# A change to a kernel

A Trainium2 kernel in Tile. Each change is traced through the code before it is run; then its result is given, and at the end why.

## The inputs

From the reference program:

~~~python
D_MODEL = 1024
BATCH = 1
SEQ = 1024
DEPTH = 2
MIX_W = D_MODEL
SSD_HEAD_DIM = 64
SSD_INNER = MIX_W // 2
SSD_HEADS = SSD_INNER // SSD_HEAD_DIM
SSD_GROUPS = 2
SSD_HPG = SSD_HEADS // SSD_GROUPS
SSD_STATE = 128
SSD_CONV_K = 4
SSD_CHUNK = 256
SSD_CONV_CH = SSD_INNER + 2 * SSD_GROUPS * SSD_STATE
SSD_PROJ_W = SSD_INNER + SSD_CONV_CH + SSD_HEADS
POOL_W = MIX_W // 4
POOL_WINDOWS = (2, 4, 8, 16)
POOL_GROUPS = len(POOL_WINDOWS)
POOL_CH = POOL_W // POOL_GROUPS
ATT_HEAD_DIM = 64
ATT_W = MIX_W - SSD_INNER - POOL_W
ATT_HEADS = ATT_W // ATT_HEAD_DIM
ATT_PATTERNS = ((128, 1), (512, 4), (2048, 16))
ATT_BLOCK = 128
ROT_DIM = ATT_HEAD_DIM // 4
ROPE_THETA = 500000.0
IN_W = SSD_PROJ_W + POOL_W + 3 * ATT_W
FFN_DIM = 2816
FFN_CONV_K = 3
NORM_EPS = 1e-6
kernel_name = "hybrid_ssd_pool_dilated_attn_trunk"
F32 = jnp.float32
_drawn_inputs = setup_inputs
def setup_inputs(seed: int = 0) -> dict:
    key = jax.random.key(seed)
    ks = jax.random.split(key, 24)
    nrm = lambda k, shape, scale: jax.random.normal(k, shape, F32) * scale
    dt = jnp.exp(jax.random.uniform(ks[9], (DEPTH, SSD_HEADS), F32) * (math.log(0.1) - math.log(0.001))
                 + math.log(0.001))
    return {
        "x": nrm(ks[0], (BATCH, SEQ, D_MODEL), 1.0),
        "c": nrm(ks[1], (BATCH, D_MODEL), 1.0),
        "positions": (jax.random.randint(ks[2], (BATCH, 1), 0, 1024, jnp.int32)
                      + jnp.arange(SEQ, dtype=jnp.int32)[None, :]),
        "ada_w": nrm(ks[3], (DEPTH, D_MODEL, 6 * D_MODEL), 0.5 * D_MODEL ** -0.5),
        "ada_b": nrm(ks[4], (DEPTH, 6 * D_MODEL), 0.02),
        "norm1_g": 1.0 + nrm(ks[5], (DEPTH, D_MODEL), 0.02),
        "w_in": nrm(ks[6], (DEPTH, D_MODEL, IN_W), D_MODEL ** -0.5),
        "ssd_conv_w": nrm(ks[7], (DEPTH, SSD_CONV_K, SSD_CONV_CH), SSD_CONV_K ** -0.5),
        "ssd_conv_b": nrm(ks[8], (DEPTH, SSD_CONV_CH), 0.02),
        "ssd_dt_bias": dt + jnp.log(-jnp.expm1(-dt)),
        "ssd_a_log": jnp.log(jax.random.uniform(ks[10], (DEPTH, SSD_HEADS), F32, 1.0, 16.0)),
        "ssd_d": 1.0 + nrm(ks[11], (DEPTH, SSD_HEADS), 0.02),
        "ssd_norm_g": 1.0 + nrm(ks[12], (DEPTH, SSD_INNER), 0.02),
        "pool_w": nrm(ks[13], (DEPTH, POOL_GROUPS, POOL_CH, POOL_CH), POOL_CH ** -0.5),
        "pool_scale": 1.0 + nrm(ks[14], (DEPTH, POOL_W), 0.02),
        "w_out": nrm(ks[15], (DEPTH, MIX_W, D_MODEL), MIX_W ** -0.5),
        "norm2_g": 1.0 + nrm(ks[16], (DEPTH, D_MODEL), 0.02),
        "ffn_up": nrm(ks[17], (DEPTH, D_MODEL, 2 * FFN_DIM), D_MODEL ** -0.5),
        "ffn_conv_w": nrm(ks[18], (DEPTH, FFN_CONV_K, 2 * FFN_DIM), FFN_CONV_K ** -0.5),
        "ffn_conv_b": nrm(ks[19], (DEPTH, 2 * FFN_DIM), 0.02),
        "ffn_down": nrm(ks[20], (DEPTH, FFN_DIM, D_MODEL), FFN_DIM ** -0.5),
        "final_g": 1.0 + nrm(ks[21], (D_MODEL,), 0.02),
    }
def setup_inputs(seed=0):
    import zlib
    import numpy as np
    out = dict(_drawn_inputs(seed))
    spreads = {}
    factors = {'norm1_g': 5.718,
     'ssd_conv_b': 29.745,
     'ssd_d': 64.0,
     'ssd_norm_g': 48.961,
     'pool_scale': 8.0,
     'norm2_g': 6.903,
     'ffn_conv_b': 7.22,
     'final_g': 7.428}
    for name, (base, spread) in spreads.items():
        noise = np.random.default_rng([zlib.crc32(name.encode()), seed]).standard_normal(out[name].shape)
        drawn = base * np.exp(spread * noise) if base else spread * noise
        out[name] = __import__('jax').numpy.asarray(drawn.astype(out[name].dtype))
    for name, factor in factors.items():
        out[name] = (out[name] * factor).astype(out[name].dtype)
    return out
~~~

## The kernel

This version passes the check below. Parts that the changes do not touch are left out, as marked.

~~~python
import math
from contextlib import ExitStack
import concourse.bass as bass
import concourse.tile as tile
from concourse import mybir
from concourse._compat import with_exitstack
F32 = mybir.dt.float32
F32R = mybir.dt.float32r
I32 = mybir.dt.int32
AF = mybir.ActivationFunctionType
ALU = mybir.AluOpType
PSUM = bass.MemoryType.PSUM
T = 1024
D = 1024
L = 2
EPS = 1e-6
NFF = 22
GROUPS = (4, 4, 4, 4, 2, 4)
ORDER = ("a1 A1 B0 a1 A1 C0 a3 A1 a2 A2 X0 A2 a3 A1 a1 X1 A1 a2 b1 z0 b2 s1 A1 B1 A1 b1 s1 b2 s1 A1 s1 b2 z1 "
         "s1 A1 b1 s3 b4 C1 A2 s1 A1 X3 A1 X2 A3 u0 m1 t1 A2 m1 t1 A1 t1 u1 A1 z2 p0 p1 o t1 z3 t2 x q1 t2 y "
         "q3 n1 v0 q3 n1 q1 v1")
START = "x0 x1 c0 h0 w0 S0 S1 C0 R0 R1 H0 X0 M0 c1 h1 w1 C1 H1 N1"
WP4 = 8 * 132
RING = ("ex",) * 6 + ("pm", "pt") * 2 + ("xd", "bc", "th") * 2
CUTS = ((0, 512, 1024), (0, 512, 1024), (0, 512, 768, 1024))
_COLS = [("n1g", 8), ("n2g", 8), ("adab", 48), ("cw", 32), ("cb", 8), ("sng", 4), ("psc", 2),
         ("dsk", 4), ("dtb", 8), ("alog", 8)]
_OFF = {}
# ... lines 29 to 32 left out
NPAR = _n
CH_B = (4, 8)
CH_C = (5, 9)
CH_XS = (6, 7, 10, 11)
CH_Z = (12, 13, 14, 15)
CH_U = (16, 17)
@with_exitstack
def tile_trunk(ctx, tc, xT_d, c_d, ck_d, adas_d, pos_d, par_d, pff_d, fg_d, adaw_d, win_d, wv_d, poolw_d, wout_d, up_d, down2_d, down_d,
# ... lines 41 to 45 left out
    const = ctx.enter_context(tc.tile_pool(name="const", bufs=1))
    hp = ctx.enter_context(tc.tile_pool(name="hp", bufs=16))
    iop = ctx.enter_context(tc.tile_pool(name="iop", bufs=16))
    p4p = ctx.enter_context(tc.tile_pool(name="p4p", bufs=3))
    p2p = ctx.enter_context(tc.tile_pool(name="p2p", bufs=3))
    rawp = ctx.enter_context(tc.tile_pool(name="rawp", bufs=2))
    whp = ctx.enter_context(tc.tile_pool(name="whp", bufs=4))
    wlp = ctx.enter_context(tc.tile_pool(name="wlp", bufs=4))
    smp = ctx.enter_context(tc.tile_pool(name="smp", bufs=2))
    psA = ctx.enter_context(tc.tile_pool(name="psA", bufs=2, space=PSUM))
    psB = ctx.enter_context(tc.tile_pool(name="psB", bufs=4, space=PSUM))
    drp = ctx.enter_context(tc.tile_pool(name="drp", bufs=1, space=bass.MemoryType.DRAM))
    nosync = mybir.DependencyInfo(mybir.DependencyClass.NoSync, mybir.DependencyReason.DATA)
    def after(ins, dep, info=nosync):
        if dep is not None:
            tc.add_manual_dep(ins.ins, dep.ins.name, info, reason="order of the phases")
        return ins
    def ht(name):
        return hp.tile([128, T], F32R, tag="h", name=name)
    def io(name, dt=F32):
        return iop.tile([128, T], dt, tag="io", name=name)
    def p4(name, dt=F32, n=T):
        return p4p.tile([128, WP4], dt, tag="p4", name=name)[:, 0:n]
    def p2(name, tag, bufs):
        return p2p.tile([128, 512], F32, tag=tag, name=name, bufs=bufs)
    def pa(name):
        return psA.tile([128, T], F32, tag="pa", name=name)
    def pb(name, tag):
        return psB.tile([128, 512], F32, tag=tag, name=name, bufs=2 if tag == "ps" else 1)
    def sm(name, n, tag=None, bufs=None):
        return smp.tile([128, n], F32, tag=tag or name, name=name, bufs=bufs or 1)
    HALF = (slice(0, 512), slice(512, 1024))
    PARTS = [[slice(a, b) for a, b in zip(p, p[1:])] for p in CUTS]
    ident = const.tile([128, 128], F32, name="ident")
    tri = const.tile([128, 128], F32, name="tri")
    ones = const.tile([128, 128], F32, name="ones")
    neg = const.tile([128, 512], F32, name="neg")
    crow = const.tile([128, 40], F32, name="crow")
    fg = const.tile([128, 8], F32, name="fg")
    eps = const.tile([128, 1], F32, name="eps")
    cact = const.tile([128, D], F32, name="cact")
    ccol = const.tile([128, 8], F32, name="ccol")
    par = [const.tile([128, NPAR], F32, name=f"par{l}") for l in range(L)]
    mod = [const.tile([128, 48], F32, name=f"mod{l}") for l in range(L)]
    mod2 = const.tile([128, 8], F32, name="mod2")
    acol = [const.tile([128, 16], F32, name=f"acol{l}") for l in range(L)]
# ... lines 92 to 97 left out
    def P(l, key, i=0, n=1):
        o = _OFF[key] + i
        return par[l][:, o:o + n]
# ... lines 101 to 103 left out
    def ada_col(l, j, take=None):
        for i in range(2):
            r = take("araw") if take else rawp.tile([128, 528], F32, tag="raw", name="araw")[:, 0:512]
            nc.sync.dma_start(r, adaw_d[l, j, :, HALF[i]])
            dve.scalar_tensor_tensor(r, r, 1.0, cact[:, HALF[i]], ALU.mult, ALU.mult,
                                     accum_out=mod[l][:, j:j + 1] if i == 0 else mod2[:, j % 8:j % 8 + 1])
        if j % 8 == 7:
            s = slice(j - 7, j + 1)
            dve.tensor_tensor(mod[l][:, s], mod[l][:, s], mod2, op=ALU.add)
            ada_fin(l, j // 8, 0, 8)
    def ada_fin(l, part, k, n):
        s = slice(part * 8 + k, part * 8 + k + n)
        dve.tensor_tensor(mod[l][:, s], mod[l][:, s], P(l, "adab", part * 8 + k, n), op=ALU.add)
        if part in (1, 4):
            w = (0 if part == 1 else 8) + k
            dve.scalar_tensor_tensor(acol[l][:, w:w + n], mod[l][:, s], 1.0,
                                     P(l, "n1g" if part == 1 else "n2g", k, n), ALU.add, ALU.mult)
    def wcast(raw, n):
        hi = whp.tile([128, 528], F32R, tag="wh", name="whi")
        lo = wlp.tile([128, 528], F32R, tag="wl", name="wlo")
        act.copy(hi[:, 0:n], raw)
        dve.tensor_tensor(lo[:, 0:n], raw, hi[:, 0:n].bitcast(F32), op=ALU.subtract)
        return hi, lo
    def wload(src, n):
        return [wcast(wraw(src[:, i * n:(i + 1) * n], n), n) for i in range(2)]
    def vweights(l):
        return wload(wv_d[l, 0], 528) + wload(wv_d[l, 1], 528)
    def table(dep):
        return after(nc.scalar.preload_act_table_set("natural_log_exp_and_others"), dep)
    def rstd_from(ss_ps, n, out, tmp, tab):
        after(act.activation(out, ss_ps, AF.Ln, bias=eps, scale=1.0 / n), tab)
        act.activation(out, out, AF.Exp, scale=-0.5)
        dve.scalar_tensor_tensor(tmp, out, -0.5 / n, out, ALU.mult, ALU.mult)
        dve.scalar_tensor_tensor(tmp, ss_ps, n * EPS, tmp, ALU.add, ALU.mult)
        dve.scalar_tensor_tensor(out, tmp, 1.5, out, ALU.add, ALU.mult)
    def square_add(acc, t, first, eng=dve):
        if first:
            return act.activation(acc, t, AF.Square)
        sq = p2("sq", "nh", 3)[:, 0:acc.shape[-1]]
        r = act.activation(sq, t, AF.Square)
        eng.tensor_tensor(acc, acc, sq, op=ALU.add)
        return r
    def rstd(acc, n, tab):
        w = acc.shape[-1]
        ps = pb("ssps", "pt")[:, 0:w]
        mm(ps, ones, acc, start=True, stop=True)
        rs = p2("rs", "nr", 2)[:, 0:w]
        rstd_from(ps, n, rs, acc, tab)
        return rs
    def rstd_begin(acc, n, tag, tab):
        nb = acc.shape[-1] // 128
        ps = pa("ssps")[:, 0:512] if tag == "pa" else pb("ssps", tag)
        for b in range(nb):
            mm(ps[:, b:b + 1], acc[:, b * 128:(b + 1) * 128], ones[:, 0:1], start=True, stop=True)
        r, t = sm("rcol", 4, bufs=2), sm("rtmp", 4, bufs=2)
        rstd_from(ps[:, 0:nb], n, r[:, 0:nb], t[:, 0:nb], tab)
        return ps, r, nb
    def rstd_spread(ps, r, nb):
        for b in range(nb):
            spread_last[0] = mm(ps[:, b * 128:(b + 1) * 128], r[:, b:b + 1].to_broadcast([128, 128]), ident, start=True, stop=True)
        return ps[:, 0:nb * 128]
    spread_last = [None]
    def modulate(l, which, k, hs, rs, hi, lo):
        t = p2("ht", "nh", 3)[:, 0:rs.shape[-1]]
        dve.scalar_tensor_tensor(t, x[k][:, hs], acol[l][:, which * 8 + k:which * 8 + k + 1], rs, ALU.mult, ALU.mult)
        j = (24 if which else 0) + k
        shc = mod[l][:, j:j + 1]
        act.activation(hi[k][:, hs], t, AF.Identity, bias=shc)
        dve.scalar_tensor_tensor(lo[k][:, hs], t, shc, hi[k][:, hs].bitcast(F32), ALU.add, ALU.subtract)
    def htiles(name):
        t = [(ht(f"{name}h"), ht(f"{name}l")) for _ in range(8)]
        return [a for a, _ in t], [b for _, b in t]
    def gemm(ps, w, hi, lo, s, kk):
        n = len(w)
        for i in range(n):
            (wh, wl), k = w[i], kk[i]
            mm(ps, wh, hi[k][:, s], start=i == 0, stop=False)
            mm(ps, wh, lo[k][:, s], start=False, stop=False)
            mm(ps, wl, hi[k][:, s], start=False, stop=i == n - 1)
    def cols(hi, lo, n):
        return [(hi[:, k * 128:(k + 1) * 128], lo[:, k * 128:(k + 1) * 128]) for k in range(n)]
    def chunk_w(src):
        return [w for hi, lo in wload(src, 512) for w in cols(hi, lo, 4)]
    def proj_half(w, ps, hi, lo, hf):
        gemm(ps[:, HALF[hf]], w, hi, lo, HALF[hf], range(8))
    def proj(src, hi, lo, name, begun=None):
        if begun:
            w, ps = begun
        else:
            w, ps = chunk_w(src), pa(name)
            proj_half(w, ps, hi, lo, 0)
        proj_half(w, ps, hi, lo, 1)
        return ps
    def wspare(raw, p4s):
        if p4s:
            t = p4("wkeep", F32R)
            hi, lo = t[:, 0:512], t[:, 512:1024]
        else:
            hi, lo = [p2p.tile([128, 512], F32R, tag="th", name="wkeep", bufs=2)[:] for _ in range(2)]
        act.copy(hi, raw)
        dve.tensor_tensor(lo, raw, hi.bitcast(F32), op=ALU.subtract)
        return cols(hi, lo, 4)
    def wraw(src, n):
        raw = rawp.tile([128, 528], F32, tag="raw", name="wraw")
        nc.sync.dma_start(raw[:, 0:n], src)
        return raw[:, 0:n]
# ... lines 210 to 213 left out
    def start(t):
# ... lines 215 to 217 left out
        if i == "x":
            for k in ks:
                x.append(io(f"x{k}"))
                nc.sync.dma_start(x[k], xT_d[k])
        elif i == "S":
# ... lines 223 to 229 left out
        elif i == "c":
            if n == 1:
                scr[n] = [p2("sraw", t, m) for t, m in (("nh", 3),) * 3 + (("pm", 2),) * 2 + (("pt", 2),) * 2 + (("th", 2),)]
            else:
                scr[n] = [r[:, s] for r in [io("sraw") for _ in ks] for s in HALF]
            for j, r in enumerate(scr[n]):
                nc.sync.dma_start(r, adas_d[n * 4 + j // 2, :, HALF[j % 2]])
        elif i == "h":
            shr[n] = [io("araw") for _ in ks]
            for k in ks:
                nc.sync.dma_start(shr[n][k % 4], adaw_d[0, k])
# ... lines 241 to 247 left out
        elif i == "C":
            row = pb("scrow", "ps")
            for j in range(8):
                mm(row[0:1], ccol[:, j:j + 1], scr[n][j], start=j == 0, stop=j == 7)
            rsb = p2("scr", "th", 2)
            act.copy(rsb[0:1], row[0:1])
            col = pb("sccol", "po")
            for j in range(4):
                mm(col[:, j:j + 1], rsb[0:1, j * 128:(j + 1) * 128], ones[0:1, 0:1], start=True, stop=True)
            act.copy(mod[0][:, 8 + n * 4:12 + n * 4], col[:, 0:4])
            ada_fin(0, 1, n * 4, 4)
        elif i == "R":
            if n == 0:
                rss.extend(rstd_begin(acc[:, HALF[hf]], D, ("pt", "pa")[hf], xtab) for hf in range(2))
            else:
                for hf in range(2):
# ... lines 264 to 267 left out
        elif i == "M":
            for k in ks:
                t = p4("xt")
                act.activation(t, x[k], AF.Identity, scale=acol[0][:, k:k + 1], bias=mod[0][:, k:k + 1])
                act.copy(hh[0][k], t)
                last = dve.tensor_tensor(hh[1][k], t, hh[0][k].bitcast(F32), op=ALU.subtract)
        else:
            for k in ks:
                t = p4("xt")
                shc = mod[0][:, k:k + 1]
                dve.scalar_tensor_tensor(t, x[k], acol[0][:, k:k + 1], rs, ALU.mult, ALU.mult)
                act.activation(hh[0][k], t, AF.Identity, bias=shc)
                last = dve.scalar_tensor_tensor(hh[1][k], t, shc, hh[0][k].bitcast(F32), ALU.add, ALU.subtract)
    last = xtab = None
    for t in START.split():
        start(t)
    nc.scalar.dma_start(crow, crow_d)
    posi = smp.tile([128, 64], I32, tag="dtsp", name="posi", bufs=1)
    nc.scalar.dma_start(posi, pos_d)
    trig_d = drp.tile([2, 8, 2, T], F32, name="trig_d")
    rope_d = drp.tile([128, T], F32, name="rope_d")
# ... lines 289 to 292 left out
    x_d = drp.tile([8, 128, T], F32, name="x_d")
    def rope_table(dep):
        trig = p2("trig", "pt", 2)[:, 0:192].rearrange("p (i t) -> p i t", i=3)
        ang = sm("ang", 64, tag="u1")
        kk_ = sm("angk", 64, tag="u2")
        rr = sm("angr", 64, tag="rc")
        after(dve.tensor_copy(ang, posi), last)
        dve.tensor_scalar(ang, ang, crow[:, 0:1], None, op0=ALU.mult)
        MAGIC = 1.5 * 2.0 ** 23
# ... lines 302 to 309 left out
        PI_ = 3.1415925
        dve.tensor_scalar(rr, rr, PI_, -PI_, op0=ALU.min, op1=ALU.max)
        after(act.activation(trig[:, 1, :], rr, AF.Sin), dep)
        dve.tensor_scalar(trig[:, 2, :], trig[:, 1, :], -1.0, None, op0=ALU.mult)
        dve.tensor_scalar(kk_, rr, math.pi / 2, -2 * math.pi, op0=ALU.is_gt, op1=ALU.mult)
# ... lines 315 to 319 left out
    def mixer_start(l, hi, lo, wv):
        vs = [io(f"V{i}")[:].rearrange("p (b n) -> p b n", n=256) for i in range(2)]
        return {"l": l, "h": (hi, lo), "w": wv, "V": vs, "dt": sm("dtt", 64)}
    def vproj(st, blocks, tags):
        tiles = []
        for t in tags:
# ... lines 326 to 328 left out
            else:
                tiles.append(pb("vps", t)[:, 0:264])
        hi, lo = st["h"]
        for k in range(8):
            wh, wl = st["w"][k // 2]
            o = (k % 2) * 264
            for ps, b in zip(tiles, blocks):
                hc = hi[k][:, b * 128:(b + 1) * 128]
                lc = lo[k][:, b * 128:(b + 1) * 128]
                mm(ps, hc, wh[:, o:o + 264], start=k == 0, stop=False)
                mm(ps, hc, wl[:, o:o + 264], start=False, stop=False)
                mm(ps, lc, wh[:, o:o + 264], start=False, stop=k == 7)
        for ps, b in zip(tiles, blocks):
            r = act.copy(st["V"][b // 4][:, b % 4, :], ps[:, 0:256])
            dve.tensor_tensor(st["dt"][:, b * 8:b * 8 + 8], ps[:, 256:264], P(st["l"], "dtb", 0, 8), op=ALU.add)
        return r
    def layer(l, hi, lo, end, st):
# ... lines 346 to 350 left out
        def qkproj(ch):
            ps = proj(win_d[l, ch], hi, lo, f"qk{ch}", st.get(ch))
            q = io(f"qk{ch}")
            act.copy(q, ps)
            qk[ch] = q
        def rope(j):
            R = p4("R")
            at = [(qk[2 * j + i][48:80], 32 * i) for i in range(2)]
            for t, p in at:
                nc.gpsimd.dma_start(R[p:p + 32], t)
                for i in range(2):
                    nc.gpsimd.dma_start(R[64 + p + i:96 + p:2], t[1 - i::2])
            dve.tensor_tensor(R, R, rt, op=ALU.mult)
            dve.tensor_tensor(R[0:64], R[0:64], R[64:128], op=ALU.add)
            for t, p in at:
                nc.gpsimd.dma_start(t, R[p:p + 32])
        if l == 0:
            st = mixer_start(l, hi, lo, wv0)
            rope_table(vproj(st, range(8), ("pa", "pa", "ps", "ps", "pt", "po")))
        rt = io("rt")
        if l == 0:
            for i in range(2):
# ... lines 373 to 380 left out
        if l > 0:
            vproj(st, range(4, 8), ("ps", "ps", "pt", "po"))
        Vr, dtt = st["V"], st["dt"]
        rope(0)
# ... lines 385 to 387 left out
        VX = io("VX")
        vx = VX[:].rearrange("p (r n) -> p r n", r=4)
        v_d = drp.tile([T, 256], F32, name=f"v_d{l}")
# ... lines 391 to 395 left out
        def vdiag(j):
            VY = io("VY")
            vy = VY[:].rearrange("p (i r n) -> p i r n", i=2, r=4)
            for hh in range(2):
                pr = slice(64 * hh, 64 * hh + 64)
                nc.gpsimd.memset(vy[pr, :, :, 64 - 64 * hh:128 - 64 * hh], 0.0)
                for i in range(2):
                    src = v_d[512 * i * (1 - hh):512 * i * (1 - hh) + 256].rearrange("(q r) n -> q r n", r=4)
                    c = (2 * j + hh) * 64
                    nc.scalar.dma_start(vy[pr, i, :, 64 * hh:64 * hh + 64], src[:, :, c:c + 64])
            return vy
# ... lines 407 to 420 left out
        na = sm("na", 8)
        after(act.activation(na, P(l, "alog", 0, 8), AF.Exp), e)
        da = sm("da", 64, tag="rc")
        dve.scalar_tensor_tensor(da[:].rearrange("p (b h) -> p b h", h=8), dtsp[:].rearrange("p (b h) -> p b h", h=8),
                                 -1.0, na[:].unsqueeze(1).to_broadcast([128, 8, 8]), ALU.mult, ALU.mult)
        aps = pb("acsps", "pt")
        mm(aps[:, 0:64], tri, da, start=True, stop=True)
        mm(aps[:, 64:128], ones, da, start=True, stop=True)
        acs = sm("acs", 64)
        dve.tensor_copy(acs, aps[:, 0:64])
# ... lines 431 to 436 left out
        acs_d = drp.tile([8, 2, 512], F32, name=f"acs_d{l}")
        for hf in range(2):
            tp = pb("acsTp", "pt")
            for c in range(4):
                nc.tensor.transpose(tp[0:8, c * 128:c * 128 + 128], acs3[:, hf * 4 + c, :], ident)
            at = p2("acsT", "th", 2)
            act.copy(at[0:8], tp[0:8])
            nc.gpsimd.dma_start(acs_d[hf * 4:hf * 4 + 4].rearrange("c g (h t) -> (g h) c t", h=4),
# ... lines 445 to 448 left out
        def stack(j):
            q, k = qk[2 * j], qk[2 * j + 1]
            qq = [io(f"qq{h}", F32R) for h in range(2)]
            kk = [io(f"kk{h}", F32R) for h in range(2)]
            ql = [io(f"ql{h}", F32R) for h in range(2)]
            rows = (slice(0, 64), slice(64, 128))
            for h in range(2):
# ... lines 456 to 463 left out
        def softmax(S, spans, stats, P):
            nm = sm("nm", 4, bufs=3)
            for c, (a, b, m, mx, ls) in enumerate(spans):
                dve.tensor_tensor_reduce(P[:, a:b], S[:, a:b], neg[:, m:m + b - a], 1.0, -3e38, ALU.add, ALU.max, mx)
            nv = nm[:, 0:len(spans)]
            dve.tensor_scalar(nv if len(stats.shape) == 2 else nv.rearrange("p (t h) -> p t h", h=2), stats, -0.125, None,
                              op0=ALU.mult)
            for c, (a, b, m, mx, ls) in enumerate(spans):
                act.activation(P[:, a:b], P[:, a:b], AF.Exp, bias=nm[:, c:c + 1], scale=0.125, accum_out=ls)
        def attention(j):
            qq, kk, ql = stack(j)
            vy = vdiag(j)
            OF, OT, OL = p4("OF", n=WP4), p4("OT", n=WP4), p4("OL", n=WP4)
# ... lines 477 to 482 left out
            for r in range(4):
                S = pb("S", "ps")
                P = p2("P", "pm", 2)
                spans = []
                for t, (o, n) in enumerate(((0, 64), (128, 192))):
                    for hh in range(2):
                        a = o + n * hh
                        mm(S[:, a:a + n], qc[hh][:, t, r, :], kc[hh][:, r, 0:n], start=True, stop=False)
                        mm(S[:, a:a + n], lc[hh][:, t, r, :], kc[hh][:, r, 0:n], start=False, stop=True)
                        spans.append((a, a + n, 256 + 64 * t, of[:, r, t, 128 + hh:129 + hh], of[:, r, t, 130 + hh:131 + hh]))
                softmax(S, spans, of[:, r, :, 128:130], P)
                tp = pb("PTp", "pt")
                for c, b in enumerate((0, 256, 128, 384)):
                    nc.tensor.transpose(tp[:, c * 128:c * 128 + 128], P[:, b:b + 128], ident)
                PT = p2("PT", "pt", 2)
                act.copy(PT, tp)
                O = pb("O", "po")
                mm(O[:, 0:128], PT[:, 0:128], vy[:, 0, r, :], start=True, stop=True)
                mm(O[:, 128:256], PT[:, 128:256], vy[:, 1, r, :], start=True, stop=False)
                for hh in range(2):
                    c = (2 * j + hh) * 64
                    mm(O[:, 128 + 64 * hh:192 + 64 * hh], PT[:, 256 + 128 * hh:384 + 128 * hh], vx[:, r, c:c + 64],
                       start=False, stop=hh == 1)
                act.copy(of[:, r, :, 0:128], O[:, 0:256].rearrange("p (t c) -> p t c", t=2))
                yield
            o_d = drp.tile([T, 132], F32, name=f"o_d{l}{j}")
# ... lines 509 to 511 left out
            for i in range(8):
                k0, n = max(i - 1, 0) * 128, min(i + 1, 2) * 128
                qs = slice(i * 128, i * 128 + 128)
                S = pb("S", "ps")
                P = p2("P", "pm", 2)
                spans = []
                for hh in range(2):
                    a = n * hh
                    mm(S[:, a:a + n], qq[hh][:, qs], kk[hh][:, k0:k0 + n], start=True, stop=False)
                    mm(S[:, a:a + n], ql[hh][:, qs], kk[hh][:, k0:k0 + n], start=False, stop=True)
                    spans.append((a, a + n, 256 - n, ol[:, i, 128 + hh:129 + hh], ol[:, i, 130 + hh:131 + hh]))
                softmax(S, spans, ol[:, i, 128:130], P)
                tp = pb("PTp", "pt")
                for c in range(2 * n // 128):
                    nc.tensor.transpose(tp[:, c * 128:c * 128 + 128], P[:, c * 128:c * 128 + 128], ident)
                PT = p2("PT", "pt", 2)
                act.copy(PT[:, 0:2 * n], tp[:, 0:2 * n])
                O = pb("O", "po")
# ... lines 530 to 538 left out
            M = sm("M", 16).rearrange("p (b h) -> p b h", h=2)
            W = sm("W", 32).rearrange("p (i b h) -> p i b h", i=2, h=2)
            Z = sm("Z", 32).rearrange("p (i b h) -> p i b h", i=2, h=2)
# ... lines 542 to 550 left out
            for i, o in enumerate(parts):
                dve.tensor_tensor(W[:, i], W[:, i], M, op=ALU.mult)
                ov = o[:, :, 0:128].rearrange("p b (h e) -> p b h e", h=2)
                dve.tensor_tensor(ov, ov, W[:, i].unsqueeze(3).to_broadcast([128, 8, 2, 64]), op=ALU.mult)
            oT[j] = io(f"oT{j}")
            for hf in range(2):
                bs = slice(4 * hf, 4 * hf + 4)
                dve.tensor_tensor(ol[:, bs, 0:128], ol[:, bs, 0:128], ot[:, bs, 0:128], op=ALU.add)
                tp = pb("oTp", "pt")
                for b in range(4):
                    nc.tensor.transpose(tp[:, b * 128:(b + 1) * 128], ol[:, 4 * hf + b, 0:128], ident)
                act.copy(oT[j][:, HALF[hf]], tp)
        def convsilu(ch, cc, name):
            ps = proj(win_d[l, ch], hi, lo, name)
            acc = io(name)
            act.activation(acc, ps, AF.Identity, bias=cwh[:, 32 + cc:33 + cc], scale=cwh[:, 24 + cc:25 + cc])
            for s in (1, 2, 3):
                w = cwh[:, (3 - s) * 8 + cc:(3 - s) * 8 + cc + 1]
                dve.scalar_tensor_tensor(acc[:, s:T], ps[:, 0:T - s], w, acc[:, s:T], ALU.mult, ALU.add)
            for hf in range(2):
                th = p2("th", "th", 2)
                act.activation(th, acc[:, HALF[hf]], AF.Tanh)
                dve.scalar_tensor_tensor(acc[:, HALF[hf]], th, 1.0, acc[:, HALF[hf]], ALU.add, ALU.mult)
            return acc
        def zsilu(j):
            ps = proj(win_d[l, CH_Z[j]], hi, lo, f"z{j}")
            z = io(f"z{j}")
            for hf in range(2):
                hs = HALF[hf]
                th = p2("th", "th", 2)
                act.activation(th, ps[:, hs], AF.Tanh, scale=0.5)
                dve.scalar_tensor_tensor(z[:, hs], th, 1.0, ps[:, hs], ALU.add, ALU.mult)
            return z
        def ssd_chunk(g, c, Bt, Ct, xs, H):
            cs = slice(c * 128, (c + 1) * 128)
            h4 = slice(g * 4, g * 4 + 4)
            pr = pb("pr", "ps")
            mm(pr[:, 0:128], Bt[:, cs], Ct[:, cs], start=True, stop=True)
            nc.tensor.transpose(pr[:, 128:256], Bt[:, cs], ident)
            for j in range(2):
                nc.tensor.transpose(pr[:, 256 + j * 128:384 + j * 128], xs[j][:, cs], ident)
            cb = smp.tile([128, 256], F32, tag="cb", name="cb", bufs=2)
            dve.tensor_tensor(cb[:, 0:128], pr[:, 0:128], tri, op=ALU.mult)
            act.copy(cb[:, 128:256], pr[:, 128:256])
            xd = smp.tile([128, 2, 4, 64], F32, tag="xd", name="xd", bufs=2)
            p4h = pr[:, 256:512].rearrange("p (h e) -> p h e", h=4)
            dve.tensor_tensor(xd[:, 0], p4h, dt3[:, c, h4].unsqueeze(2).to_broadcast([128, 4, 64]), op=ALU.mult)
            bc = smp.tile([128, 512], F32, tag="bc", name="bc", bufs=2)
            nc.gpsimd.dma_start(bc, acs_d[c, g:g + 1].to_broadcast([128, 512]))
            bc4 = bc[:].rearrange("p (j h n) -> p j h n", j=2, h=2)
            E = p2("E", "nr", 2)
            E3 = E[:, 0:256].rearrange("p (j n) -> p j n", j=2)
            Lm = p2("Lm", "nh", 3)
            L3 = Lm[:].rearrange("p (h n) -> p h n", h=4)
            for h in range(4):
                act.activation(L3[:, h], bc[:, h * 128:(h + 1) * 128], AF.Relu, scale=-1.0,
                               bias=acs[:, c * 8 + g * 4 + h:c * 8 + g * 4 + h + 1])
            if c > 0:
                for hh in range(2):
# ... lines 610 to 614 left out
            if c < 7:
                dve.tensor_tensor(xd[:, 1], xd[:, 0], ds3[:, c, h4].unsqueeze(2).to_broadcast([128, 4, 64]), op=ALU.mult)
                st = pb("st", "pt")
                mm(st[:, 0:256], cb[:, 128:256], xd[:, 1].rearrange("p h e -> p (h e)"), start=True, stop=True)
                Hn = smp.tile([128, 256], F32, tag="H", name=f"H{g}", bufs=2)
                if c == 0:
                    act.copy(Hn, st[:, 0:256])
                else:
# ... lines 623 to 625 left out
                    dve.tensor_tensor(Hn, Hn, st[:, 0:256], op=ALU.add)
            Yp = pb("Yp", "po")
            for h in range(4):
                p0 = 64 * (h % 2)
                mm(Yp[p0:p0 + 64, (h // 2) * 128:(h // 2) * 128 + 128], xd[:, 0, h, :],
                             Lm[:, h * 128:(h + 1) * 128], start=True, stop=True)
            if c > 0:
                for j in range(2):
                    mm(Yp[:, 256 + j * 128:384 + j * 128], H[:, j * 128:(j + 1) * 128], Ct[:, cs], start=True, stop=True)
            yo = Yp[:, 0:256]
            if c > 0:
# ... lines 637 to 643 left out
        def ssd_norm(g):
            Y = xs[2 * g:2 * g + 2]
            for j in range(2):
                dve.scalar_tensor_tensor(Y[j], Y[j], 0.5, z[g * 2 + j], ALU.mult, ALU.mult)
            for hf in range(2):
                hs = HALF[hf]
                acc = p2("acc", "nr", 2)[:]
                for j in range(2):
                    sq = square_add(acc, Y[j][:, hs], j == 0)
# ... lines 653 to 655 left out
                yield
        def split(src, h_, l_, halves=(0, 1)):
            for hf in halves:
                act.copy(h_[:, HALF[hf]], src[:, HALF[hf]])
                dve.tensor_tensor(l_[:, HALF[hf]], src[:, HALF[hf]], h_[:, HALF[hf]].bitcast(F32), op=ALU.subtract)
            return h_, l_
        def pool_in(cc):
            ps = proj(win_d[l, CH_U[cc]], hi, lo, f"u{cc}")
            u = io(f"u{cc}")
            act.copy(u, ps)
            return u
        def pool(cc, u):
# ... lines 668 to 670 left out
            def dbl(src, w, p0):
                o = p4("ps1")
                act.copy(o[p0:128, 0:w], src[p0:128, 0:w])
                dve.tensor_tensor(o[p0:128, w:T], src[p0:128, w:T], src[p0:128, 0:T - w], op=ALU.add)
                return o
# ... lines 676 to 681 left out
            for gi, (r, p0) in enumerate(res):
# ... lines 683 to 689 left out
                dve.tensor_tensor(pd[pp, 0:16], e[pp], u[pp, 0:16], op=ALU.subtract)
            h_, l_ = ht("plh"), ht("pll")
            pw = p2("pw", "th", 2)[:, 0:128]
            nc.scalar.dma_start(pw, poolw_d[l, cc])
            for hf in range(2):
                pp_ = pb("plp", "pt")
                mm(pp_, pw, pd[:, HALF[hf]], start=True, stop=True)
                sc = P(l, "psc", cc)
                act.activation(h_[:, HALF[hf]], pp_, AF.Identity, scale=sc)
                dve.scalar_tensor_tensor(l_[:, HALF[hf]], pp_, sc, h_[:, HALF[hf]].bitcast(F32), ALU.mult, ALU.subtract)
            return h_, l_
        todo = [p * 8 + k for p in (2, 4, 3) for k in range(8)] if l == 0 else []
        oT = [None, None]
        Bt, Ct, xs, z, us = [None] * 2, [None] * 2, [None] * 4, [None] * 4, [None] * 2
        def ssd(g):
            H = None
            for c in range(8):
                H = ssd_chunk(g, c, Bt[g], Ct[g], xs[2 * g:2 * g + 2], H)
                yield
        def project(t):
            g, i = int(t[1]), t[0]
            if i == "B":
                Bt[g] = convsilu(CH_B[g], 4 + g, f"B{g}")
            elif i == "C":
                Ct[g] = convsilu(CH_C[g], 6 + g, f"C{g}")
            elif i == "X":
                xs[g] = convsilu(CH_XS[g], g, f"xs{g}")
            elif i == "z":
                z[g] = zsilu(g)
            else:
                us[g] = pool_in(g)
        def take(it, n):
            for _ in range(n):
                next(it, None)
        steps = {"a": attention(0), "b": attention(1), "s": ssd(0), "t": ssd(1), "m": ssd_norm(0), "n": ssd_norm(1)}
        pl, x = [], []
        for t in ORDER.split():
# ... lines 727 to 734 left out
            elif t == "x":
                for k in range(8):
                    x.append(io(f"xx{l}_{k}"))
                    nc.scalar.dma_start(x[k], x_src[k])
            elif t[0] == "p":
# ... lines 740 to 743 left out
            elif t == "y":
                yh = [io("yh", F32R) for _ in range(4)]
                yl = [io("yl", F32R) for _ in range(2)] + [ht("yl") for _ in range(2)]
                for j in range(2):
                    split(xs[j], yh[j], yl[j])
# ... lines 749 to 752 left out
    def ffn(l, ys, end):
        nonlocal x
        xf_d = drp.tile([8, 128, T], F32, name=f"xf_d{l}")
        act_d = [drp.tile([128, T], F32, name=f"act_d{l}_{f}") for f in range(NFF)]
        H0, H1 = HALF
        dsh = sm("dsh", 4)
        dve.tensor_tensor(dsh, mod[l][:, 28:32], mod[l][:, 24:28], op=ALU.subtract)
        acol2 = lambda k: acol[l][:, 8 + k:9 + k]
        sh2 = lambda k: mod[l][:, 24 + k:25 + k]
        ops = {n: [None] * 4 for n in ("B11", "B21", "B22", "T1", "T2", "T3", "T4")}
        ring = [0]
        def wr(name, dt=F32):
            ring[0] += 1
            t = RING[(ring[0] - 1) % len(RING)]
            return (smp if t in ("xd", "bc") else p2p).tile([128, 512], dt, tag=t, name=name, bufs=RING.count(t))[:]
        def both(t):
            return t[:, H0], t[:, H1]
        def store(k, hs):
            nc.scalar.dma_start(xf_d[k, :, hs], x[k][:, hs])
        def first_half(k, hs, rs):
            t = x[k][:, hs]
            dve.scalar_tensor_tensor(t, t, acol2(k), rs, ALU.mult, ALU.mult)
            n = "B11" if k < 4 else "B21"
            h_, l_ = ops[n][k % 4] = both(ht(n))
            act.activation(h_, t, AF.Identity, bias=sh2(k))
            dve.scalar_tensor_tensor(l_, t, sh2(k), h_.bitcast(F32), ALU.add, ALU.subtract)
        def hl(h_, l_, raw):
            act.copy(h_, raw)
            dve.tensor_tensor(l_, raw, h_.bitcast(F32), op=ALU.subtract)
        def others(rs):
            for k in range(8):
                t = x[k][:, H1]
                dve.scalar_tensor_tensor(t, t, acol2(k), rs, ALU.mult, ALU.mult)
                if k < 4:
                    nc.gpsimd.tensor_tensor(x[k][:, H0], t, x[k][:, H0], op=ALU.subtract)
            t2 = [r[:, h] for r in (p4("T2"), p4("T2")) for h in HALF]
            for j in range(4):
                dve.scalar_tensor_tensor(t2[j], x[j + 4][:, H1], sh2(j + 4), x[j][:, H0], ALU.add, ALU.subtract)
                h24, l24 = ht("T24h"), ht("T24l")
                ops["T2"][j], ops["T4"][j] = zip(both(h24), both(l24))
                hl(*ops["T2"][j], t2[j])
            yield "T2"
            for j in range(4):
                h13, l13 = io("T13h", F32R), io("T13l", F32R)
                ops["T1"][j], ops["T3"][j] = zip(both(h13), both(l13))
                hl(*ops["T1"][j], x[j][:, H0])
            yield "T1"
            for j in range(4):
                t12 = x[j][:, H1]
                dve.scalar_tensor_tensor(t12, x[j + 4][:, H1], dsh[:, j:j + 1], t12, ALU.add, ALU.subtract)
                hl(*ops["T3"][j], t12)
            yield "T3"
            for j in range(4):
                t21 = x[j + 4][:, H0]
                dve.scalar_tensor_tensor(t21, t21, sh2(j + 4), t2[j], ALU.add, ALU.subtract)
                hl(*ops["T4"][j], t21)
            yield "T4"
            for j in range(4):
                t22 = x[j + 4][:, H1]
                h_, l_ = ops["B22"][j] = both(io("B22", F32R))
                act.activation(h_, t22, AF.Identity, bias=sh2(j + 4))
                dve.scalar_tensor_tensor(l_, t22, sh2(j + 4), h_.bitcast(F32), ALU.add, ALU.subtract)
            yield "B22"
        steps, made = [], {"B11", "B21"}
        def second_half(hs, rs):
            steps.append(others(rs))
        def product(ps, raw, name, first, dep=None, w=None):
            while name not in made:
                made.add(next(steps[0]))
            wh, wl = w or wcast(raw, 512)
            for k in range(4):
                c = slice(k * 128, k * 128 + 128)
                h_, l_ = ops[name][k]
                after(mm(ps, wh[:, c], h_, start=first and k == 0, stop=False, skip_group_check=not first), dep)
                mm(ps, wh[:, c], l_, start=False, stop=False, skip_group_check=not first)
                mm(ps, wl[:, c], h_, start=False, stop=k == 3, skip_group_check=not first)
        pas = []
        def chain(f):
            if f % 2 == 0:
                pas.append(pa("px"))
            return pas[-1][:, HALF[f % 2]]
        units = {}
        class Unit:
            pass
        def up_w(name, c, i):
            t = wr(name)
            nc.sync.dma_start(t, up_d[l, c, :, HALF[i]])
            return t
        FIRST = ((0, 0), (0, 1), (1, 0), (1, 1), (2, 0), (3, 0), (2, 1))
        def begin():
            for i, (f, second) in enumerate(FIRST):
                raw, w = wraw(up_d[l, f, :, HALF[second]], 512), None
                if i > 3:
                    w = wr("wkeep", F32R), wr("wkeep", F32R)
                    hl(*w, raw)
                if not second:
                    units.setdefault(f, Unit()).X = chain(f)
                    product(units[f].X, raw, "B11", True, spread_last[0] if i == 3 else None, w)
                else:
                    units[f].V1 = pb("pv", ("ps", "ps", "po")[f])
                    product(units[f].V1, raw, "B21", True, spread_last[0] if i == 3 else None, w)
        def prepare(f):
            u = units.setdefault(f, Unit())
            begun = any(g == f for g, _ in FIRST)
            op = nc.gpsimd.tensor_tensor
            u.A11, u.S3, u.A22 = up_w("A11", f, 0), up_w("A21", NFF + f, 0), up_w("A22", NFF + f, 1)
            u.S1 = wr("S1")
            u.S2 = u.A11 if begun else wr("S2")
            op(u.S1, u.S3, u.A22, op=ALU.add)
            op(u.S3, u.A11, u.S3, op=ALU.subtract)
            op(u.S2, u.S1, u.A11, op=ALU.subtract)
            u.A12 = up_w("A12", f, 1)
            u.S4 = u.A12 if (f, 1) in FIRST else wr("S4")
            op(u.S4, u.A12, u.S2, op=ALU.subtract)
        def evict(t, ps):
            with tc.high_priority():
                act.copy(t, ps)
            return t
        def add(t, ps, s):
            with tc.high_priority():
                dve.tensor_tensor(t, ps, s, op=ALU.add)
        def unit(f):
            if f:
                p = units[f - 1]
            if f < NFF:
                if f > 1:
                    prepare(f)
                u = units[f]
                begun = hasattr(u, "X")
                if not begun:
                    u.X = chain(f)
                    product(u.X, u.A11, "B11", True)
                s1 = evict(p2("s1", "nh", 3), u.X)
            if f:
                product(p.X, p.A22, "T4", False)
                evict(p.U[:, H0], p.X)
            if f < NFF:
                product(u.X, u.S2, "T2", False)
                u.U2 = evict(p2("U2", "nr", 2), u.X)
            last = f == NFF - 1
            if last:
                u.V1 = pb("pv", ("ps", "po")[f % 2])
                product(u.V1, u.A12, "B21", True)
            if f:
                product(p.V, p.S4, "B22", False)
                add(p.G[:, H1], p.V, p.U2)
            if f > 1:
                finish(f - 2)
            if f == NFF:
                return
            u.V = pb("pv", ("pt", "ps", "ps", "pt")[f] if f < 4 else ("ps", "pt")[f % 2])
            if f == 0:
                product(u.V, u.S1, "T1", True)
            product(u.X, u.S3, "T3", False)
            U3 = evict(p2("U3", "nh", 3), u.X)
            if not hasattr(u, "V1"):
                u.V1 = pb("pv", ("ps", "po")[f % 2])
                product(u.V1, u.A12, "B21", True)
            u.G, u.U = io("G"), io("U")
            add(u.G[:, H0], u.V1, s1)
            if f:
                product(u.V, u.S1, "T1", True)
            add(u.U[:, H1], u.V, U3)
        def conv(t, cc, name):
            acc = p4(name)
            act.activation(acc, t, AF.Identity, bias=pff[:, 132 + cc:133 + cc], scale=pff[:, 88 + cc:89 + cc])
            for s in (1, 2):
                dve.scalar_tensor_tensor(acc[:, s:T], t[:, 0:T - s], pff[:, (2 - s) * 44 + cc:(2 - s) * 44 + cc + 1],
                                         acc[:, s:T], ALU.mult, ALU.add)
            return acc
        pff = sm("pff", 176)
        nc.scalar.dma_start(pff, pff_d[l])
        prepare(0)
        prepare(1)
        accum_last(wout_d[l, 1], ys, 16, l, None, PARTS[0], first_half, begin, second_half, store)
        todo = [(0, 40 + k) for k in range(8)] + [(1, p * 8 + k) for p in (1, 0, 2, 4, 3, 5) for k in range(8)] if l == 0 else []
        def ada(n, take=None):
            for _ in range(n):
                if todo:
                    ada_col(*todo.pop(0), take)
        def acts(fs, pool):
            out = []
            for f in fs:
                h_, l_ = pool("ah"), pool("al")
                for hs in HALF:
                    raw = wr("raw")
                    nc.sync.dma_start(raw, act_d[f][:, hs])
                    act.copy(h_[:, hs], raw)
                    dve.tensor_tensor(l_[:, hs], raw, h_[:, hs].bitcast(F32), op=ALU.subtract)
                out.append((h_, l_))
            return out
        si = None
        def finish(f):
            nonlocal si
            p = units.pop(f)
            g = conv(p.G, f, "fg")
            u = conv(p.U, NFF + f, "fu")
            si = act.activation(g, g, AF.Silu)
            dve.tensor_tensor(g, g, u, op=ALU.mult)
            nc.sync.dma_start(act_d[f], g)
        for f in range(NFF + 1):
            if f == NFF:
                m0 = acts(range(GROUPS[0]), ht)
            unit(f)
            if f > 6 and f % 2:
                ada(1)
        finish(NFF - 1)
        x = []
        for k in range(8):
            x.append(io(f"xd{l}_{k}"))
            nc.scalar.dma_start(x[k], xf_d[k])
        f0 = 0
        for g, n in enumerate(GROUPS):
            fs = range(f0, f0 + n)
            f0 += n
            if g == len(GROUPS) - 1:
                accum_last(down_d[l, g - 1], acts(fs, lambda m: io(m, F32R)), 40, l, si, *end)
            else:
                m = acts(fs, ht) if g else m0
# ... lines 972 to 974 left out
    def accum(ps, n, hs, gcol, l):
        dve.scalar_tensor_tensor(x[n][:, hs], ps, mod[l][:, gcol + n:gcol + n + 1], x[n][:, hs],
                                 ALU.mult, ALU.add)
    def acc_ps():
        cnt_[0] += 1
        return pb("dn", ("ps", "ps", "po")[cnt_[0] % 3])
    def wquad(src, n, kept, m=4):
        raw = wraw(src[n], m * 128)
        return wspare(raw, n < 7) if kept and n > 3 else cols(*wcast(raw, m * 128), m)
    def accum_group(src, m, gcol, l):
        mh, ml = zip(*m)
        for n in range(8):
            w = wquad(src, n, False, len(m))
            ps = pa("dq")
            for hs in HALF:
                gemm(ps[:, hs], w, mh, ml, hs, range(len(m)))
            dve.scalar_tensor_tensor(x[n], ps, mod[l][:, gcol + n:gcol + n + 1], x[n], ALU.mult, ALU.add)
            yield
    def accum_last(src, m, gcol, l, dep, parts, then, early, rest=None, store=None):
        mh, ml = zip(*m)
        tab = table(dep)
        w, done = [], None
        for hs in parts:
            acc = p2("acc", "nr", 2)[:, 0:hs.stop - hs.start]
            for n in range(8):
                if not done:
                    w.append(wquad(src, n, True))
                elif early:
                    then(n, *done)
# ... lines 1004 to 1008 left out
                square_add(acc, x[n][:, hs], n == 0, nc.gpsimd if rest and n < 7 else dve)
                if done and not early:
                    then(n, *done)
            done = hs, rstd_spread(*rstd_begin(acc, D, "pt", tab))
        if early:
            early()
# ... lines 1015 to 1019 left out
    def final(k, hs, rs):
        t = x[k][:, hs]
        dve.scalar_tensor_tensor(t, t, fg[:, k:k + 1], rs, ALU.mult, ALU.mult)
        nc.sync.dma_start(out_d[k, :, hs], t)
    st = {}
    for l in range(L):
        if l + 1 < L:
            nxt, nst = [], {}
            def mod1(k, hs, rs):
                if not nxt:
                    nxt.extend(htiles("h1"))
                modulate(l + 1, 0, k, hs, rs, *nxt)
            def first_mixer():
                n = l + 1
                nst.update(mixer_start(n, *nxt, vweights(n)))
                vproj(nst, range(4), ("pa", "pa"))
                for ch in range(2):
                    w = [c for i in range(2) for c in wspare(wraw(win_d[n, ch, :, HALF[i]], 512), ch + i < 2)]
                    nst[ch] = (w, pa("qk0"))
                    proj_half(*nst[ch], *nxt, 0)
                for k in range(8):
                    nc.scalar.dma_start(x_d[k], x[k])
# ... lines 1042 to 1045 left out
_OUT = "out_dram"
# ... lines 1047 to 1071 left out
def layout(i):
# ... lines 1073 to 1080 left out
    o["pos"] = con(np.tile(a["positions"].reshape(16, 64), (8, 1)))
    def col(v, n):
        return v.reshape(n, 128).T
# ... lines 1084 to 1123 left out
def kernel(**inputs):
    import concourse.bacc as _bacc
    from concourse.bass_utils import run_bass_kernel_spmd as _run
    nc = _bacc.Bacc("TRN2", target_bir_lowering=False, num_devices=1, dynamic_dma_scratch_size=4096)
    arrays, args = {}, []
    for name, v in layout(inputs).items():
        arrays[f"in_{name}"] = v
        args.append(nc.dram_tensor(f"in_{name}", v.shape, mybir.dt.from_np(v.dtype), kind="ExternalInput").ap())
    args.append(nc.dram_tensor(_OUT, (8, 128, T), F32, kind="ExternalOutput").ap())
# ... lines 1133 to 1138 left out
~~~

## The check

Each version is built for the chip and then run in the instruction-level simulator with its race detector on. The run must end, and the outputs must be finite and agree with the reference within bounds. A version can fail by a data race, a semaphore race, a deadlock, NaN or inf, wrong values, a read of memory that it has not written, or a refusal by the build. The simulator fills memory that was never written with NaN and refuses most reads of bytes that still belong to an earlier tile. Tile gives a tile its slot at its first write; tiles of one tag take their slots in the order in which the code first writes them, while other ready work may be reordered; a deadlock over slots is found when the kernel is built. The race detector takes semaphore waits and drains, with what follows from them, as order. Queue order serves between TensorE's matmuls and transposes, except in the row-tile case below; on another engine it does not order a compute instruction's write after an earlier compute instruction's read, whatever the distance. It also counts as data races, when nothing orders them, two engines on one PSUM bank and 32-partition quadrant, reads included; two matmuls from different row tiles of one tiling mode into one bank and quadrant; and two Pool instructions in which different Q7 cores both read or both write the same 16 partitions, the cores being counted from each operand's start partition. A wait on an engine's compute instruction covers its earlier compute instructions. Most reads of SBUF or PSUM bytes last written under another tensor's name are refused, padding included.

## Change 1, to the kernel above

~~~diff
--- before.py
+++ after.py
@@ -802,6 +802,7 @@
                 dve.scalar_tensor_tensor(t12, x[j + 4][:, H1], dsh[:, j:j + 1], t12, ALU.add, ALU.subtract)
                 hl(*ops["T3"][j], t12)
             yield "T3"
+            b22 = [io("B22", F32R) for _ in range(4)]
             for j in range(4):
                 t21 = x[j + 4][:, H0]
                 dve.scalar_tensor_tensor(t21, t21, sh2(j + 4), t2[j], ALU.add, ALU.subtract)
@@ -809,7 +810,7 @@
             yield "T4"
             for j in range(4):
                 t22 = x[j + 4][:, H1]
-                h_, l_ = ops["B22"][j] = both(io("B22", F32R))
+                h_, l_ = ops["B22"][j] = both(b22[j])
                 act.activation(h_, t22, AF.Identity, bias=sh2(j + 4))
                 dve.scalar_tensor_tensor(l_, t22, sh2(j + 4), h_.bitcast(F32), ALU.add, ALU.subtract)
             yield "B22"
@@ -871,48 +872,73 @@
         def add(t, ps, s):
             with tc.high_priority():
                 dve.tensor_tensor(t, ps, s, op=ALU.add)
-        def unit(f):
-            if f:
-                p = units[f - 1]
-            if f < NFF:
-                if f > 1:
-                    prepare(f)
-                u = units[f]
-                begun = hasattr(u, "X")
-                if not begun:
-                    u.X = chain(f)
-                    product(u.X, u.A11, "B11", True)
-                s1 = evict(p2("s1", "nh", 3), u.X)
-            if f:
-                product(p.X, p.A22, "T4", False)
-                evict(p.U[:, H0], p.X)
-            if f < NFF:
-                product(u.X, u.S2, "T2", False)
-                u.U2 = evict(p2("U2", "nr", 2), u.X)
-            last = f == NFF - 1
-            if last:
-                u.V1 = pb("pv", ("ps", "po")[f % 2])
-                product(u.V1, u.A12, "B21", True)
-            if f:
-                product(p.V, p.S4, "B22", False)
-                add(p.G[:, H1], p.V, p.U2)
-            if f > 1:
-                finish(f - 2)
-            if f == NFF:
-                return
-            u.V = pb("pv", ("pt", "ps", "ps", "pt")[f] if f < 4 else ("ps", "pt")[f % 2])
-            if f == 0:
-                product(u.V, u.S1, "T1", True)
+        def p1(f):
+            u = units[f]
+            if not hasattr(u, "X"):
+                u.X = chain(f)
+                product(u.X, u.A11, "B11", True)
+            u.s1 = evict(p2("s1", "nh", 3), u.X)
+        def p6(f):
+            u = units[f]
+            product(u.X, u.S2, "T2", False)
+            u.U2 = evict(p2("U2", "nr", 2), u.X)
+        def p7(f):
+            u = units[f]
             product(u.X, u.S3, "T3", False)
-            U3 = evict(p2("U3", "nh", 3), u.X)
+            u.U3 = evict(p2("U3", "nh", 3), u.X)
+        def p4_(f):
+            u = units[f]
+            product(u.X, u.A22, "T4", False)
+            evict(u.U[:, H0], u.X)
+        def p2_(f):
+            u = units[f]
             if not hasattr(u, "V1"):
                 u.V1 = pb("pv", ("ps", "po")[f % 2])
                 product(u.V1, u.A12, "B21", True)
+        def p5(f):
+            u = units[f]
+            u.V = pb("pv", ("pt", "ps", "ps", "pt")[f] if f < 4 else ("ps", "pt")[f % 2])
+            product(u.V, u.S1, "T1", True)
             u.G, u.U = io("G"), io("U")
-            add(u.G[:, H0], u.V1, s1)
-            if f:
-                product(u.V, u.S1, "T1", True)
-            add(u.U[:, H1], u.V, U3)
+            add(u.G[:, H0], u.V1, u.s1)
+        def p5_end(f):
+            u = units[f]
+            add(u.U[:, H1], u.V, u.U3)
+        def p3(f):
+            u = units[f]
+            product(u.V, u.S4, "B22", False)
+            add(u.G[:, H1], u.V, u.U2)
+        def unit(f):
+            if f == 0:
+                for g in (0, 1):
+                    p1(g)
+                    p6(g)
+                p5(0)
+                p7(0)
+                p5_end(0)
+                return
+            if f == 1:
+                p7(1)
+                p4_(0)
+                p5(1)
+                p5_end(1)
+                p3(0)
+                return
+            if f < NFF:
+                prepare(f)
+                p1(f)
+            p4_(f - 1)
+            if f < NFF:
+                p6(f)
+            if f == NFF - 1:
+                p2_(f)
+            p3(f - 1)
+            finish(f - 2)
+            if f < NFF:
+                p7(f)
+                p2_(f)
+                p5(f)
+                p5_end(f)
         def conv(t, cc, name):
             acc = p4(name)
             act.activation(acc, t, AF.Identity, bias=pff[:, 132 + cc:133 + cc], scale=pff[:, 88 + cc:89 + cc])
~~~

### Trace

1. Hunks in the diff's order.
   - Hunk 1, in `others`: adds `b22 = [io("B22", F32R) for _ in range(4)]` after `yield "T3"`. It touches pool `iop`, tag `io`, 16 slots.
   - Hunk 2: `both(io("B22", F32R))` becomes `both(b22[j])`. Same tag and shape [128,1024].
   - Hunk 3: `unit` is split into `p1`, `p6`, `p7`, `p4_`, `p2_`, `p5`, `p5_end` and `p3`, with special orders for f = 0 and f = 1. It touches PSUM tags `pa`, `ps`, `pt`, `po`; SBUF tags `nh` (3), `nr` (2) and `io` (G, U); and the generator order of `others`.

2. Hunk 1 and hunk 2 alone. The list is built by the generator's fourth advance, before the T4 arithmetic. The tiles' first writes remain `act.activation(h_, t22, AF.Identity, ...)` in the fifth advance. A tile takes its slot at its first write, so the earlier tile() calls reserve nothing. The place of B22 in the `io` order is still set by when the fifth advance runs.

3. Generator order under the new `unit`. `product` runs `while name not in made: made.add(next(steps[0]))`.
   - Trip f=0: `p1(0)` finds X begun; `p6(0)` asks for T2; `p1(1)` and `p6(1)` add nothing; `p5(0)` asks for T1; `p7(0)` asks for T3.
   - Trip f=1: `p7(1)` has T3 already; `p4_(0)` asks for T4; `p5(1)` has T1; `p3(0)` asks for B22.
   - The names come in the order in which the generator yields them, so no operand in `ops` is still None when read. This closes for missing operands.

4. PSUM for the first trips. `FIRST` contains (0,0), (1,0), (2,0), (3,0), so X(0) to X(3) exist in two `pa` tiles. V1(0) and V1(1) hold both `ps` slots, and V1(2) holds `po`. In `p5(0)`, V(0) is `pt`. In `p5(1)`, V(1) is `ps`, which needs V1(0) released by `add(u.G[:, H0], u.V1, u.s1)` of f=0. That add stands earlier in the code and does not depend on V(1). X(0) accumulates B11, T2, T3, T4 with an eviction between each, and X(1) sits in the other bank of the pair. No circle here.

5. Tags `nh` and `nr`. s1(0), s1(1) and U3(0) fill the three `nh` slots. U3(1) needs one back, and the G(0) add reads s1(0) and frees it. U2(0) and U2(1) fill `nr`; U2(2) comes at f=2, after `p3(0)` has read U2(0) at f=1. These fit provided that `p3(0)` can finish, which rests on tag `io`.

6. Tag `io` at the start of the units. `iop` has `bufs=16`. The trunk tiles x[0..7] of the ffn come from `x.append(io(f"xx{l}_{k}"))`: 8 slots. The T1 stage creates `io("T13h", F32R), io("T13l", F32R)` for j = 0..3: 8 slots. The total is 16 after T1. The T13 tiles carry the T1 and T3 operands, which `product` reads in every unit up to f=21, so they stay. `accum_last` is partly left out; any further live `io` tile would only tighten the count.

7. Does G(0) already block? In `p5(0)` its first write, `add(u.G[:, H0], ...)`, now stands before the T3 stage, with all 16 slots taken. The T3 stage writes `t12 = x[j][:, H1]` in place and `hl(*ops["T3"][j], t12)` into the halves of T13 tiles, which already have slots. T3 therefore needs no new `io` slot, is ready, and may be scheduled past the waiting add. After it, x[0..3] have had their last access: the printed T4 stage uses `x[j + 4][:, H0]` and `t2[j]`, and B22 uses `x[j + 4][:, H1]`. Four slots come free. G(0) takes one, and U(0), first written in `p5_end(0)`, takes a second. This step closes without a block.

8. Trip f=1. `p4_(0)` runs the T4 stage. It writes x[4..7] in place and the T4 halves, which lie in `ht` tiles, so no `io` slot is taken. None is freed either: x[4..7] are still needed by `t22 = x[j + 4][:, H1]`. Its eviction goes to `u.U[:, H0]` of unit 0, already placed. Then `p5(1)` first writes G(1) (third free slot) and `p5_end(1)` first writes U(1) (fourth free slot). The count is T13 8 + x[4..7] 4 + G(0), U(0), G(1), U(1) 4 = 16.

9. `p3(0)` now asks for B22. The fifth advance first writes b22[0] through `act.activation(h_, t22, ...)`, where t22 is x[4][:, H1]. Which of the 16 tiles could be released first?
   - x[4] is read by that very activation and by the following `scalar_tensor_tensor`. x[5..7] are read by the writes of b22[1..3], which come after b22[0] in the tag's order.
   - The T13 tiles are read by later units' T1 and T3 products.
   - G(0) still awaits `add(u.G[:, H1], u.V, u.U2)`, which needs the B22 product. G(0) and U(0) are then read by `conv` in `finish(0)`, at f=2.
   - G(1) and U(1) need `p3(1)` and `p4_(1)`, with `finish(1)` at f=3. `p3(1)` also reads the B22 operand.
   No tile can go before b22[0] is written, and b22[0] cannot be written before one goes.

10. Could reordering save it, with b22[0] written before G(1)? Tiles of one tag are first written in the code's order, and `p5(1)` and `p5_end(1)` stand before `p3(0)`. The `high_priority` around the adds does not push them behind B22 either. Step 2 showed that the early list does not count as a first write.

11. Checking the count against the passing code. There G(0) and U(0) are first written after T3, and at f=1 `product(p.V, p.S4, "B22", False)` comes before `u.G, u.U = io("G"), io("U")` are written. The four free slots go to G(0), U(0), b22[0] and b22[1]. Writing b22[0] and b22[1] releases x[4] and x[5] for b22[2] and b22[3], and x[6] and x[7] then go to G(1) and U(1). That fits exactly 16, so the constant agrees, and the pool has no spare slot for the new order.

12. Remaining places. For f from 2 to 20 the order is p1, p4_, p6, p3, finish(f-2), p7, p2_, p5, p5_end, with the G and U of f-2 released before those of f. At f=21, `p2_` runs before `p3` and its second call finds V1 present. At f=22, only `p4_(21)`, `p3(21)` and `finish(20)` run, followed by the separate `finish(NFF - 1)`. `u.s1` and `u.U3` are set before they are read. The new forms keep the engines, shapes and memories of the old adds and copies, so no illegal operand appears.

13. Weighing. The one fault is the circle over `io` slots at f=1 of layer 0: the first write of b22[0] waits for a slot that only work behind B22 can release. It holds on every schedule and is met while Tile allocates slots, before anything runs. The forecast is a deadlock found by the build.

Verdict before the run: it deadlocks (chance of passing: 4 in 100).

### Result

The version deadlocked.

~~~text
DeadlockException: Deadlock detected!
Tile pff_13347 (needed by I-13348, InstDMACopy from kernel.py::950) is waiting for a slot of tag 'pff' (without tag= or offset=, a tile's tag is its name) of pool 'smp' (bufs=1); all of that tag's slots are held by pff_3913.
Tile B22_4627 (needed by I-4681, InstActivation from kernel.py::814) is waiting for a slot of tag 'io' of pool 'iop' (bufs=16); all of that tag's slots are held by G_4575, G_4677, T13h_4543, T13h_4547, T13h_4551, T13h_4555, T13l_4544, T13l_4548, T13l_4552, T13l_4556, U_4576, U_4678, xx0_4_3494, xx0_5_3496, xx0_6_3498, xx0_7_3500.
Tile A12_5122 (needed by I-5123, InstDMACopy from kernel.py::840) is waiting for a slot of tag 'pt' of pool 'p2p' (bufs=2); all of that tag's slots are held by A12_4833, A22_4827.
Tile A21_5265 (needed by I-5266, InstDMACopy from kernel.py::840) is waiting for a slot of tag 'xd' of pool 'smp' (bufs=2); all of that tag's slots are held by A22_4962, S4_4835.
Tile U2_4754 (needed by I-4755, InstTensorCopy from kernel.py::870) is waiting for a slot of tag 'nr' of pool 'p2p' (bufs=2); all of that tag's slots are held by U2_4520, U2_4540.
Tile A22_5267 (needed by I-5268, InstDMACopy from kernel.py::840) is waiting for a slot of tag 'bc' of pool 'smp' (bufs=2); all of that tag's slots are held by A11_4958, S1_4964.
Tile whi_4856 (needed by I-4858, InstTensorCopy from kernel.py::124) is waiting for a slot of tag 'wh' of pool 'whp' (bufs=4); all of that tag's slots are held by whi_4689, whi_4756, whi_4784, whi_4839.
Tile A22_5115 (needed by I-5116, InstDMACopy from kernel.py::840) is waiting for a slot of tag 'ex' of pool 'p2p' (bufs=6); all of that tag's slots are held by A11_4823, A11_5111, A12_4716, A12_4969, A21_5113, S4_4971.
Tile wraw_7947 (needed by I-7948, InstDMACopy from kernel.py::208) is waiting for a slot of tag 'raw' of pool 'rawp' (bufs=2); all of that tag's slots are held by wraw_7865, wraw_7903.
[cut]
~~~

## Trying a fix

Steps 8 to 10 found it: B22_4627, from the second line of the message, needs a slot of `io`, whose 16 holders are the tiles counted there. B22 must be written before G(1) and U(1), so `p3(0)` belongs before `p5(1)`.

~~~diff
--- before.py
+++ after.py
@@ -921,7 +921,7 @@
                 p7(1)
                 p4_(0)
+                p3(0)
                 p5(1)
                 p5_end(1)
-                p3(0)
                 return
             if f < NFF:
~~~

After G(0) and U(0) two slots are free for b22[0] and b22[1]; their writes release x[4] and x[5] for the other two, and x[6] and x[7] make room for G(1) and U(1): exactly 16 again. V(0), U2(0) and S4 of unit 0 are ready by then, and the sums keep their order. The counts for `nh`, `nr`, the ring and PSUM also close, so only a wait hidden behind left-out lines remains a risk. Chance of passing: 90 in 100.

The patched version passed the check.

The pass confirms that B22 before G(1) and U(1) fits the 16 slots in this check; the patched version was not run on a chip. That B22 must be written before G(1) as well is stricter than the count: with G(1) placed, one slot is still free for b22[0], whose work releases x[4], and so on down to x[7], which makes room for U(1). By the count, B22 ahead of the first write of U(1) alone would do; this was not tried. The patch cures the fault and adds no dependency. It gives up one piece of the new order, `p5(1)` ahead of `p3(0)`; the rest of the change stays. Another place is to advance `others` to B22 before the first write in `p5(1)`. The early `b22` list was not tested alone.

## Why change 1 failed

The rules are those given under the check: a tile takes its slot at its first write, and the first writes of one tag follow code order. A first write in a full tag therefore needs a release that does not depend on that write.

Before the change, `product(p.V, p.S4, "B22", False)` stood ahead of the first writes of `u.G` and `u.U` of unit 1. B22 thus reached the two free slots first, and its own work released the slots that the later tiles took.

On a chip. The build stops while the instructions are being ordered, so no program exists and nothing reaches a chip.

The trace in hindsight. Steps 8 and 9 decided it, and the holders in the message are the 16 tiles counted there. The waiting first write of B22 bears out step 2: the list made earlier held no slot. The pass of the patched version agrees with step 11's recount. Step 6 noted that `accum_last` is partly left out; the list of holders shows no further live `io` tile. The trace named no second fault, and the patched version, which keeps step 12's order for the later units, passed with it.

To carry over. When a reorder moves first writes of tiles within one full tag, replay the slots in first-write order, and check that each tile asking for a slot can get one from work that does not wait on that tile itself. Moving only the tile() call earlier reserves nothing.
